# A change to a kernel

A Trainium2 kernel in raw Bass. Each change is traced through the code before it is run; then its result is given, and at the end why.

## The inputs

From the reference program:

~~~python
D_MODEL = 1024
BATCH = 1
SEQ = 256
DEPTH = 2
PLE_DIM = 256
EPS = 1e-6
CHUNK = 64
ROPE_THETA = 10000.0
RET_HEADS = 4
RET_DK = 128
RET_DV = 256
RET_QK = RET_HEADS * RET_DK
RET_V = RET_HEADS * RET_DV
GDN_HEADS = 8
GDN_DK = 128
GDN_DV = 128
GDN_QK = GDN_HEADS * GDN_DK
GDN_V = GDN_HEADS * GDN_DV
GDN_CONV_DIM = 2 * GDN_QK + GDN_V
CONV_WIDTH = 4
D_FF = 2816
N_EXPERTS = 8
TOP_K = 2
D_FF_EXPERT = 1408
N_DENSE = (DEPTH + 1) // 2
N_MOE = DEPTH // 2
OFF_RQ = RET_QK
OFF_RK = OFF_RQ + RET_QK
OFF_RV = OFF_RK + RET_V
OFF_RG = OFF_RV + RET_V
OFF_GQKV = OFF_RG + GDN_CONV_DIM
OFF_GZ = OFF_GQKV + GDN_V
OFF_GA = OFF_GZ + GDN_HEADS
OFF_GB = OFF_GA + GDN_HEADS
OFF_MG_RET = OFF_GB + D_MODEL
D_IN = OFF_MG_RET + D_MODEL
SPLIT_IDX = (OFF_RQ, OFF_RK, OFF_RV, OFF_RG, OFF_GQKV, OFF_GZ, OFF_GA, OFF_GB, OFF_MG_RET)
N_MIXERS = 2
N_A_LAYERS = (DEPTH + 1) // 2
N_B_LAYERS = DEPTH // 2
HG_EXPAND = 128
HG_HEADS = D_MODEL // HG_EXPAND
HG_KDIM = HG_EXPAND
HG_CHUNK = 32
def setup_inputs(seed=0):
    out = dict(first_inputs(seed))
    for name, value in second_inputs(seed + 1).items():
        if name != "x":
            out[name + "_2"] = value
    return out
def setup_inputs(seed=0):
    import zlib
    import numpy as np
    out = dict(_drawn_inputs(seed))
    spreads = {}
    factors = {'norm_ple': 8.0}
    for name, (base, spread) in spreads.items():
        noise = np.random.default_rng([zlib.crc32(name.encode()), seed]).standard_normal(out[name].shape)
        drawn = base * np.exp(spread * noise) if base else spread * noise
        out[name] = jnp.asarray(drawn.astype(out[name].dtype))
    for name, factor in factors.items():
        out[name] = (out[name] * factor).astype(out[name].dtype)
    return out
~~~

## The kernel

This version passes the check below. Parts that the changes do not touch are left out, as marked.

~~~python
from contextlib import ExitStack
import numpy as np
import concourse.bass as bass
from concourse import mybir
F32 = mybir.dt.float32
U32 = mybir.dt.uint32
I32 = mybir.dt.int32
ALU = mybir.AluOpType
ACT = mybir.ActivationFunctionType
AX = mybir.AxisListType.X
P = 128
T = 256
# ... lines 13 to 15 left out
DEPTH = 2
EPS = 1e-6
RET_H = 4
GH = 8
HALF = 4
# ... lines 21 to 57 left out
    half = 64
# ... lines 59 to 76 left out
def host_layout(x):
# ... lines 78 to 83 left out
    for l in range(DEPTH):
# ... lines 85 to 90 left out
        b[f"alog{l}"] = np.broadcast_to(x["a_log"][l][None, :], (P, GH))
        b[f"dtb{l}"] = np.broadcast_to(x["dt_bias"][l][None, :], (P, GH))
# ... lines 93 to 100 left out
def build(nc, columns, ins, out, unit_freed):
    ctx = ExitStack()
    with ctx:
# ... lines 104 to 115 left out
        work = sb("work", [P, 26 * 1024])
# ... lines 117 to 163 left out
        v_beta, dec_arg, dec_exp, dec_mask, kb_out, a_out = (
            sem(n) for n in ("v_beta", "dec_arg", "dec_exp", "dec_mask", "kb_out", "a_out"))
# ... lines 166 to 314 left out
        full_at, bank_at = {}, {}
        current = [None]
        def tick(s_, by=1):
            ticks[id(s_)] = ticks.get(id(s_), 0) + by
            last[0] = (s_, ticks[id(s_)])
            if s_ is psum_full:
                full_at[current[0]] = last[0]
# ... lines 322 to 332 left out
        def filled(name):
            full_at[name] = last[0]
        def full(eng, name):
            eng.wait_ge(*full_at[name])
# ... lines 337 to 376 left out
        def linear_t_tile(pe, acc, w, half, m, src, first=None):
# ... lines 378 to 483 left out
        def quad_snaps(act, slab, snaps, which=("P4", "P1", "P5", "P6")):
# ... lines 485 to 794 left out
        def rope_dve(dve, n, dst, sin, half, scale=None, ready=None):
# ... lines 796 to 870 left out
                    mm = pe.matmul(acc[:, 256:512], s[:, T:384], v[:, 1, :], start=False, stop=True)
                mm.then_inc(tick(psum_full), 1)
        def norm_sum_pe(pe, l, j, slot):
            pe.wait_ge(sq_out, 4 * l + j + 1)
            acc = take_unit(pe, f"nrm{l}{j}", slot)
            for i in range(2):
                mm = pe.matmul(acc[:, i * 512:(i + 1) * 512], ones, sq[j % 2][:, i * 512:(i + 1) * 512],
                               start=True, stop=True)
            mm.then_inc(tick(psum_full), 1)
        def decay_pe(pe, l, slot):
            acc = take_unit(pe, f"ab{l}", slot)
            wab = col(f"wab{l}").rearrange("p (k c) -> p k c", c=16)
            for t in range(TT):
                for k in range(KT):
                    mm = pe.matmul(acc[:, t * 16:(t + 1) * 16], uT[:, k, t * P:(t + 1) * P], wab[:, k, :],
                                   start=(k == 0), stop=(k == KT - 1))
            mm.then_inc(tick(psum_full), 1)
        def mixer_tail_pe(pe, l):
            s = [(slot_of[f"rets1{l}"] + 1 + i) % 4 for i in range(4)]
            beside = s[0:2]
            retention_pe(pe, l, ("o0", "s2"), beside)
            for what, phase in quad_phases_pe(pe, f"gq{l}", False, slots=(s[2], s[3])):
                phase()
                if what in RET_BESIDE:
                    retention_pe(pe, l, (RET_BESIDE[what],), beside)
            for what, phase in quad_phases_pe(pe, f"gk{l}", False, slots=(s[0], s[1])):
                phase()
                if what == "P6":
                    norm_sum_pe(pe, l, 0, s[2])
            for what, phase in quad_phases_pe(pe, f"gv{l}", False, slots=(s[2], s[3])):
                phase()
                if what == "P4":
                    norm_sum_pe(pe, l, 1, s[0])
                if what == "P6":
                    norm_sum_pe(pe, l, 2, s[1])
            for what, phase in quad_phases_pe(pe, f"gz{l}", True, slots=(s[0], s[1])):
                phase()
                if what == "P4":
                    decay_pe(pe, l, s[3])
                if what == "P5":
                    norm_sum_pe(pe, l, 3, s[2])
            next_slot[0] = s[2]
            pe.wait_ge(conv_out, 6 * l + 6)
            for t in range(TT):
                acc = take_unit(pe, f"v{l}{t}")
                for n in range(GH):
                    mm = pe.transpose(acc[:, n * P:(n + 1) * P], cv[:, 16 + n, t * P:(t + 1) * P], ident)
                mm.then_inc(tick(psum_full), 1)
            pe.wait_ge(g_ready, l + 1)
            acc = take_unit(pe, f"gc{l}")
            g0, g1 = gbeta[:, :, 0], gbeta[:, :, 1]
            pe.matmul(acc[:, 0:GH], triu, g0, start=True, stop=True)
            pe.matmul(acc[:, GH:2 * GH], ones, g0, start=True, stop=False)
            mm = pe.matmul(acc[:, GH:2 * GH], triu, g1, start=False, stop=True)
            mm.then_inc(tick(psum_full), 1)
            turn_pe(pe, f"oret{l}", o_ret)
            next_slot[0], ring_pairs[0] = 0, 3
            for half in range(2):
                solve_pe(pe, l, half)
            next_slot[0], ring_pairs[0] = 0, 4
            halves_pe(pe, f"ogdn{l}", o_gdn, gdn_lo, l + 1, f"brgdn{l}", f"brgdn{l}", oT)
            for j in range(2):
                linear_t(pe, f"wo{l}", f"wo{l}{j}", merged, early=bool(j),
                         ready=lambda half: pe.wait_ge(merged_out, 4 * l + 3 + half))
        BESIDE = (("mgret", 0), ("brret", 0), ("mgret", 1), ("brret", 1), ("mggdn", 0), ("mggdn", 1))
        beside_slab = [None]
        def beside_pe(pe, l, i):
            name, j = BESIDE[i // 8]
            part, m = i // 4 % 2, i % 4
            unit = f"{name}{l}{j}"
            src = oT if name == "brret" else uT
            if name == "brret" and i % 16 == 8 and j == 0:
                pe.wait_ge(t_by_dve, turned(f"oret{l}"))
                pe.wait_ge(t_by_act, turned(f"oret{l}"))
            if i % 8 == 0:
                take_unit(pe, unit, 3)
            if m == 0:
                beside_slab[0] = take_slab(pe, f"{name}{l}")
            mm = linear_t_tile(pe, ps[slot_of[unit]], beside_slab[0], part, m, src)
            if m == 3:
# ... lines 951 to 956 stand in the diff
                acc = take_unit(pe, f"sp{l}{n}")
                b = bc[n % 2]
                pe.matmul(acc[:, 0:T], b[:, 0, :], triu_ones, start=True, stop=False)
                pe.matmul(acc[:, P:T], b[:, 1, :], triu, start=False, stop=True)
                pe.matmul(acc[:, 512:640], b[:, 2, :], ident, start=True, stop=True)
                pe.matmul(acc[:, 640:768], b[:, 3, :], ident, start=True, stop=True).then_inc(tick(psum_full), 1)
            def gram(n):
                i = l * GH + n
                pe.wait_ge(kb_out, i + 1)
                acc = take_unit(pe, f"gr{l}{n}")
                k, q = cv[:, 8 + n, :], cv[:, n, :]
                pe.matmul(acc[:, 0:T], k[:, 0:P], kb[n % 2], start=True, stop=True)
                pe.matmul(acc[:, T:384], k[:, P:T], kb[n % 2][:, P:T], start=True, stop=True)
                pe.matmul(acc[:, 512:768], k[:, 0:P], q, start=True, stop=True)
                pe.matmul(acc[:, 768:896], k[:, P:T], q[:, P:T], start=True, stop=True).then_inc(tick(psum_full), 1)
# ... lines 972 to 982 stand in the diff
                beside_pe(pe, l, 24 * half + i)
            s = 2 * l + half
            pe.wait_ge(x_out, 13 * s + 1)
            acc = take_unit(pe, f"x0{l}{half}")
            for i in range(8):
                mm = pe.transpose(acc[:, i * P:(i + 1) * P], XT[:, i, :], ident)
            mm.then_inc(tick(psum_full), 1)
            for lev in range(1, 7):
                pe.wait_ge(c_out, 7 * s + lev + 1)
                pe.wait_ge(x_out, 13 * s + 2 * lev)
                acc = take_unit(pe, f"m{lev}{l}{half}")
                for i in range(8):
                    mm = pe.matmul(acc[:, i * P:(i + 1) * P], CT[:, i, :], X[:, i, :], start=True, stop=True)
                mm.then_inc(tick(psum_full), 1)
                beside_pe(pe, l, 24 * half + 10 + 2 * lev)
                pe.wait_ge(m_out, 6 * s + lev)
                if lev < 6:
                    acc = take_unit(pe, f"p{lev}{l}{half}")
                    for i in range(8):
                        mm = pe.matmul(acc[:, i * P:(i + 1) * P], XT[:, i, :], MS[:, i, :], start=True, stop=True)
                    mm.then_inc(tick(psum_full), 1)
                acc = take_unit(pe, f"q{lev}{l}{half}")
                for i in range(8):
                    mm = pe.matmul(acc[:, i * P:(i + 1) * P], MS[:, i, :], XT[:, i, :], start=True, stop=True)
                mm.then_inc(tick(psum_full), 1)
                beside_pe(pe, l, 24 * half + 11 + 2 * lev)
            pe.wait_ge(x_out, 13 * s + 13)
            acc = take_unit(pe, f"u1{l}{half}")
            for i in range(HALF):
# ... lines 1012 to 1028 stand in the diff
                c = slice(i * P, (i + 1) * P)
                c2 = slice(512 + i * P, 512 + (i + 1) * P)
                pe.matmul(acc[:, c], QK[:, i, 0:P], U1[:, c], start=True, stop=True)
                pe.matmul(acc[:, c2], QK[:, i, P:T], U1[:, c], start=True, stop=False)
                mm = pe.matmul(acc[:, c2], QK[:, i, T:384], U2[:, c], start=False, stop=True)
            mm.then_inc(tick(psum_full), 1)
        def mixer_act(act, l):
            if l == 0:
                norm_act(act, "mix0")
                act.wait_ge(rest_in, 16)
            for j in range(2):
                rope_act(act, 2 * l + j, f"rqk{l}{j}")
            quad_snaps(act, f"rv{l}", snap_buffers(8))
            quad_snaps(act, f"rg{l}", snap_buffers(8))
            quad_done(act, f"rg{l}")
            act.activation(o_ret, o_ret, ACT.Silu).then_inc(tick(ret_g), 1)
            gq, gk, gv, gz = f"gq{l}", f"gk{l}", f"gv{l}", f"gz{l}"
            conv_snaps = snap_buffers(24)
            act.wait_ge(rope_out, 2 * l + 2)
            quad_snaps(act, gq, conv_snaps)
            conv_tap_act(act, l, 0, gq)
            conv_tap_act(act, l, 1, gq)
            conv_snaps = snap_buffers(0)
            quad_snaps(act, gk, conv_snaps, ("P4", "P1"))
            conv_silu(act, l, 0)
            square_act(act, l, 0)
            quad_snaps(act, gk, conv_snaps, ("P5", "P6"))
            conv_silu(act, l, 1)
            square_act(act, l, 1)
            root_act(act, l, 0)
            conv_tap_act(act, l, 2, gk)
            conv_tap_act(act, l, 3, gk)
            quad_snaps(act, gv, conv_snaps, ("P4", "P1"))
            root_act(act, l, 1)
            conv_silu(act, l, 2)
            square_act(act, l, 2)
            quad_snaps(act, gv, conv_snaps, ("P5", "P6"))
            root_act(act, l, 2)
            conv_silu(act, l, 3)
            square_act(act, l, 3)
            conv_tap_act(act, l, 4, gv)
            conv_tap_act(act, l, 5, gv)
            quad_snaps(act, gz, conv_snaps, ("P4",))
            act.activation(nea, col(f"alog{l}"), ACT.Exp).then_inc(tick(ab_abs), 1)
            quad_snaps(act, gz, conv_snaps, ("P1",))
            conv_silu(act, l, 4)
            act.wait_ge(ab_x, l + 1)
            astep(act, act.activation(gab, gx, ACT.Abs))
            astep(act, act.activation(gab2, gab, ACT.Exp, scale=-1.0))
            act.activation(gab, gab2, ACT.Ln, bias=1.0).then_inc(tick(ab_soft), 1)
            acc = full(act, f"ab{l}")
            act.activation(gbeta[:, :, 2:4], acc[:, 0:32].rearrange("p (t c) -> p c t", t=TT)[:, 8:16, :], ACT.Sigmoid).then_inc(tick(ab_soft), 1)
            quad_snaps(act, gz, conv_snaps, ("P5", "P6"))
            root_act(act, l, 3)
            conv_silu(act, l, 5)
            quad_done(act, gz)
            act.activation(o_gdn, o_gdn, ACT.Silu).then_inc(tick(gz_out), 1)
# ... lines 1086 to 1095 stand in the diff
                    unit = f"m{lev}{l}{half}"
                    i_ = act.activation(MS.rearrange("p n c -> p (n c)"), full(act, unit)[:, :], ACT.Copy)
                    i_.then_inc(tick(m_out), 1)
                    free(unit)
                    if half == 1 and lev == 2:
                        merge_gate_act(act, l, "gdn", 0)
                merge_gate_act(act, l, ("ret", "gdn")[half], 1)
                for j, u in enumerate((U1, U2)):
                    unit = f"u{j + 1}{l}{half}"
# ... lines 1105 to 1110 stand in the diff
            unit = f"mg{br}{l}{j}"
            acc = full(act, unit)
            if br == "ret" and j == 1:
                act.wait_ge(merged_out, 4 * l + 1)
            act.activation(sg[2 * (br == "gdn") + j], acc[:, :], ACT.Sigmoid).then_inc(tick(sig_out), 1)
            free(unit)
        def last_tap_act(act, l, j, src):
            w = col(f"conv{l}")
            for a in range(4):
                i_ = act.activation(cacc[j % 2][:, a, :], src[:, a, :], ACT.Copy,
                                    scale=w[:, (4 * j + a) * 4 + 3:(4 * j + a) * 4 + 4])
            return i_
        def conv_tap_act(act, l, j, slab):
            n = 6 * l + j
            if j >= 2:
                act.wait_ge(conv_acc, n - 1)
                act.wait_ge(conv_out, n - 1)
            act.wait_ge(q_out, 4 * quad_no[slab] + 2 * (j % 2) + 2)
            last_tap_act(act, l, j, cin[j % 2][:, :, 3:259]).then_inc(tick(conv_in, 2), 2)
        def conv_silu(act, l, j):
            act.wait_ge(conv_acc, 6 * l + j + 1)
            act.activation(cv[:, 4 * j:4 * j + 4, :], cacc[j % 2], ACT.Silu).then_inc(tick(conv_out), 1)
        def square_act(act, l, j):
            act.wait_ge(conv_out, 6 * l + j + 1)
            if j >= 2:
                act.wait_ge(*full_at[f"nrm{l}{j - 2}"])
            act.activation(sq[j % 2], cv[:, 4 * j:4 * j + 4, :].rearrange("p a t -> p (a t)"), ACT.Square).then_inc(tick(sq_out), 1)
        def root_act(act, l, j):
            unit = f"nrm{l}{j}"
            acc = full(act, unit)
            if 4 * l + j >= 1:
                act.wait_ge(qk_norm, 4 * l + j)
            i_ = act.activation(root, acc[:, :], ACT.Ln, bias=eps)
            astep(act, i_)
            free(unit)
            act.activation(root, root, ACT.Exp, scale=-0.5).then_inc(tick(nrm_root), 1)
        def mixer_dve(dve, l):
            if l == 0:
                raw_dve(dve, "mix0", 0, KT)
                for i in range(3):
                    sq_dve(dve, "mix0", i)
            spread_dve(dve, f"mix{l}")
            for half in range(2):
                dve.wait_ge(slab_used, raw_used[f"mix{l}"] - 1 + half)
                rescale_dve(dve, 4 * half, 4 * half + 4)
            if l == 0:
                dve.wait_ge(rest_in, 16)
            token_quad_dve(dve, f"mix{l}")
            rope_dve(dve, 2 * l, qk_ret[:, 0:1024], col("sin1"), 64, rbs)
            for part in range(4):
                quad_sums_dve(dve, f"rv{l}", part)
            rope_dve(dve, 2 * l + 1, qk_ret[:, 1024:2048], col("sin1"), 64)
            for which in ("11", "12", "21"):
                quad_add_dve(dve, f"rv{l}", which, snap_buffers(8), v_ret)
            quad_add_dve(dve, f"rv{l}", "22", snap_buffers(8), v_ret)
            dve.wait_ge(q_out, 4 * (quad_no[f"rv{l}"] + 1))
            dve.nop().then_inc(tick(ret_v), 1)
            for part in range(4):
                quad_sums_dve(dve, f"rg{l}", part)
            quad_add_dve(dve, f"rg{l}", "11", snap_buffers(8), o_ret)
            def retention(what):
                n = int(what[1])
                unit = f"ret{what}{l}"
                acc = full(dve, unit)
                if what[0] == "s":
                    i_ = dve.tensor_tensor(s_ret[n % 2], acc[:, 0:384], col(f"ret{n}"), ALU.mult)
                    i_.then_inc(tick(ret_s), 1)
                    free(unit)
                    return
                for t in range(TT):
                    i_ = dve.bn_stats(bst[:, 6 * t:6 * t + 6], acc[:, t * 256:(t + 1) * 256])
                dstep(dve, i_)
                for t in range(TT):
                    i_ = dve.bn_aggr(bag[:, 2 * t:2 * t + 2], bst[:, 6 * t:6 * t + 6])
                dstep(dve, i_)
                for t in range(TT):
                    i_ = dve.tensor_scalar(brs[:, t:t + 1], bag[:, 2 * t + 1:2 * t + 2], EPS, None, ALU.add)
                i_.then_inc(tick(ret_var), 1)
                dve.wait_ge(ret_rs, 4 * l + n + 1)
                for t in range(TT):
# ... lines 1191 to 1260 left out
            dve.tensor_tensor(g2(gx), ga, col(f"dtb{l}").unsqueeze(1).broadcast_to([P, TT, GH]), ALU.add).then_inc(tick(ab_x), 1)
# ... lines 1262 to 1266 left out
            dve.wait_ge(ab_soft, 2 * l + 2)
            i_ = dve.scalar_tensor_tensor(gx, gx, 0.0, gab, ALU.max, ALU.add)
            dstep(dve, i_)
            free(f"ab{l}")
            i_ = dve.scalar_tensor_tensor(gbeta[:, :, 0:2].rearrange("p c t -> p t c"), g2(gx), -1.0,
                                     nea.unsqueeze(1).broadcast_to([P, TT, GH]), ALU.mult, ALU.mult)
            i_.then_inc(tick(g_ready), 1)
            dve.wait_ge(g_ready, l + 1)
            unit_norm(2)
            conv_taps(5)
            add(gz, "11", "12")
            unit_norm(3)
            add(gz, "21", "22")
            for t in range(TT):
                unit = f"v{l}{t}"
                acc = full(dve, unit)
                i_ = dve.tensor_tensor(vb[:, t, :].rearrange("p (n c) -> p n c", c=P), acc[:, :].rearrange("p (n c) -> p n c", c=P),
                                       gbeta[:, :, 2 + t].unsqueeze(2).broadcast_to([P, GH, P]), ALU.mult)
                i_.then_inc(tick(v_beta), 1)
                free(unit)
            unit = f"gc{l}"
            i_ = dve.tensor_copy(gcn, full(dve, unit)[:, 0:16])
            dstep(dve, i_)
            free(unit)
            turn_dve(dve, f"oret{l}", oT, col(f"ret_gn{l}"))
            for half in range(2):
                solve_dve(dve, l, half)
            turn_hi_dve(dve, f"ogdn{l}", oT, col(f"gdn_gn{l}").broadcast_to([P, KT]))
            for j in range(2):
                merge_dve(dve, l, "gdn", j)
            if l == 0:
                dve.wait_ge(merged_out, 4)
                for part in range(2):
                    sums_dve(dve, "ffn0", 0, 0, part)
            add_h(dve, [f"wo{l}{j}" for j in range(2)], f"ffn{l}")
        def merge_dve(dve, l, br, j):
            unit = f"br{br}{l}{j}"
            i = 4 * l + 2 * (br == "gdn") + j
            acc = full(dve, unit)
            dve.wait_ge(sig_out, i + 1)
            if i:
                dve.wait_ge(merged_out, i)
            m = merged[:, 4 * j:4 * j + 4, :].rearrange("p k t -> p (k t)")
            gate = sg[2 * (br == "gdn") + j]
            if br == "ret":
                dve.tensor_tensor(m, acc[:, :], gate, ALU.mult).then_inc(tick(merged_out), 1)
                free(unit)
            else:
                dstep(dve, dve.tensor_tensor(btmp, acc[:, :], gate, ALU.mult))
                free(unit)
                dve.tensor_tensor(m, m, btmp, ALU.add).then_inc(tick(merged_out), 1)
        def add_h(dve, units, following):
            for i, (a, b) in enumerate(PARTS):
                unit = units[a // 4]
                if i == 1:
                    dve.wait_ge(*bank_at[unit])
                    acc = ps[slot_of[unit]]
                else:
                    acc = full(dve, unit)
                hh = flat8(h)[:, a * T:b * T]
                dve.tensor_tensor(hh, hh, acc[:, (a % 4) * T:(a % 4 + b - a) * T], ALU.add).then_inc(tick(h_new), 1)
                if i in (0, 3):
                    free(unit)
                if i == 0 and following in RAW_ORDER:
                    raw_dve(dve, following, 0, 4)
                if i < 2:
                    sq_dve(dve, following, i)
            if following == "ffn1":
                raw_dve(dve, following, 4, KT)
            sq_dve(dve, following, 2)
            if following in RAW_ORDER and following != "ffn1":
                raw_dve(dve, following, 4, KT)
        def solve_dve(dve, l, half):
            s = 2 * l + half
            h0 = half * HALF
            def decay(n):
                unit = f"sp{l}{n}"
                acc = full(dve, unit)
                d = dec[n % 2]
                dve.tensor_scalar(d[:, 0:T], acc[:, 0:T], gcn[:, n:n + 1], 0.0, ALU.subtract, ALU.min)
# ... lines 1347 to 1355 stand in the diff
                dve.wait_ge(dec_mask, 2 * (l * GH + n) + 2)
# ... lines 1357 to 1362 stand in the diff
            idb = ident.unsqueeze(1).broadcast_to([P, 8, P])
            dve.tensor_tensor(XT, idb, CT, ALU.subtract).then_inc(tick(x_out), 1)
            unit = f"x0{l}{half}"
            i_ = dve.tensor_copy(X.rearrange("p n c -> p (n c)"), full(dve, unit)[:, :])
            i_.then_inc(tick(x_out), 1)
            free(unit)
            xf, xtf = X.rearrange("p n c -> p (n c)"), XT.rearrange("p n c -> p (n c)")
            for lev in range(1, 7):
                if lev < 6:
                    unit = f"p{lev}{l}{half}"
                    acc = full(dve, unit)
                    i_ = dve.tensor_tensor(xf, xf, acc[:, :], ALU.subtract)
                    i_.then_inc(tick(x_out), 1)
                    free(unit)
                unit = f"q{lev}{l}{half}"
                acc = full(dve, unit)
                i_ = dve.tensor_tensor(xtf, xtf, acc[:, :], ALU.subtract)
                i_.then_inc(tick(x_out), 1)
# ... lines 1381 to 1392 stand in the diff
            head_norm_dve(dve, s, f"o{l}{half}", o, hsqr)
            dve.nop().then_inc(tick(nat_ready if half else gdn_lo), 1)
        def head_norm_dve(dve, n, unit, gated, hsqr):
            dve.wait_ge(hn_sq, n + 1)
            dstep(dve, dve.tensor_reduce(hsum[:, 0:8], hsqr.rearrange("p (n c) -> p n c", c=P), AX, ALU.add))
            dve.tensor_scalar(hms[:, 0:8], hsum[:, 0:8], 1.0 / P, EPS, ALU.mult, ALU.add).then_inc(tick(hn_ms), 1)
            dve.wait_ge(hn_rs, n + 1)
            acc = full(dve, unit)
            i_ = dve.tensor_tensor(hsqr.rearrange("p (n c) -> p n c", c=P), acc[:, :].rearrange("p (n c) -> p n c", c=P),
                                   hrs[:, 0:8].unsqueeze(2).broadcast_to([P, 8, P]), ALU.mult)
            dstep(dve, i_)
            free(unit)
            src = hsqr.rearrange("p (t n c) -> p t n c", n=4, c=P) if len(gated.shape) == 4 else hsqr.rearrange("p (n c) -> p n c", c=P)
            dstep(dve, dve.tensor_tensor(gated, gated, src, ALU.mult))
        def head_norm_pool(pool, n):
            pool.wait_ge(hn_ms, n + 1)
            pool.tensor_tensor(hrs[:, 0:8], hms[:, 0:8], mhalf[:, 0:8], ALU.pow).then_inc(tick(hn_rs), 1)
        def heads_pool(pool, n, k0, k1):
            pool.wait_ge(hn_ms, n + 1)
            pool.tensor_tensor(hrs[:, k0:k1], hms[:, k0:k1], mhalf[:, k0:k1], ALU.pow).then_inc(tick(hn_rs), 1)
        def mixer_pool(pool, l):
            stat_pool(pool, f"mix{l}")
            if l == 0:
                pool.wait_ge(rest_in, 16)
            for j in range(2):
                rope_pool(pool, 2 * l + j, qk_ret[:, j * 1024:(j + 1) * 1024], col("cos1"))
            for n in range(RET_H):
                pool.wait_ge(ret_var, 4 * l + n + 1)
                pool.tensor_tensor(brs, brs, mhalf[:, 0:2], ALU.pow).then_inc(tick(ret_rs), 1)
            pool.wait_ge(g_ready, l + 1)
            def spread(n):
                if l * GH + n >= 2:
                    pool.wait_ge(kb_out, l * GH + n - 1)
                pool.tensor_copy(bc[n % 2], gbeta[:, n, :].unsqueeze(2).broadcast_to([P, 4, P])).then_inc(tick(ab_bc), 1)
            spread(0)
            for half in range(2):
                s = 2 * l + half
# ... lines 1430 to 1442 stand in the diff
                        pool.wait_ge(x_out, 13 * s + 1)
                    if lev >= 2:
                        pool.wait_ge(m_out, 6 * s + lev - 1)
                    m = col(f"mg{lev}").unsqueeze(1).broadcast_to([P, HALF, P])
                    pool.tensor_tensor(CT[:, 0:HALF, :], AT[:, :, 0:P], m, ALU.mult)
# ... lines 1448 to 1454 stand in the diff
        gbc = area(4, TT * 3 * P).rearrange("p (t r c) -> p t r c", t=TT, c=P)
        FFNS = [("ffn0", DENSE_E), ("ffn1", EXPERTS), ("sffn0", DENSE_E), ("sffn1", DENSE_E)]
        N_WIDE = 3
        w_sums = [area(17 + 2 * k, 2048) for k in range(4)]
        def quad_area(name):
            if name == "ffn1":
                return area(12, 1024), area(13, 512), area(4, 512), area(13.5, 512), area(15.25, 512)
            return area(6, 1024), area(5.5, 512), area(7, 512), area(7.5, 512), area(8, 512)
        hid_all = area(0, DENSE_T * T).rearrange("p (a t) -> p a t", t=T)
        def hid_of(name, e, g):
            if name == "ffn1":
                return hid[g][:, 0:GROUPS[g], :]
            t0 = e * FE + sum(GROUPS[:g])
            return hid_all[:, t0:t0 + GROUPS[g], :]
        def token_sums(name):
            x = area(10, 2048) if name == "ffn1" else xn.rearrange("p t d -> p (t d)")
            return [x[:, 512 * i:512 * (i + 1)].rearrange("p (k t) -> p k t", t=P) for i in range(4)]
        QUAD0 = {"ffn0": 0, "ffn1": 6, "sffn0": 6 + 3 * N_WIDE, "sffn1": 12 + 3 * N_WIDE}
        WIDE = {name_: N_WIDE if name_ == "ffn1" else e_ for name_, e_ in FFNS}
        C_PHASES, SNAPS, QUADS = 7, 4, 3
        def quad_slabs(name, e, g):
            m0 = ffn_at[name][0] + (unit_slab(N_WIDE, ("up", e, g)) if name == "ffn1" else 4 * (3 * e + g))
            return {q: m0 + i for i, q in enumerate(("g0", "u0", "u1", "g1"))}
        def quad_order(name, e, g):
            first = ("P1", "P2", "P4") if name != "ffn1" and e + g == 0 else ("P1", "P4", "P2")
            return first + ("P6", "P5", "P7", "P3")
        def slab_view(m, w):
            return ring[:, m % R, 0:4 * w].rearrange("p (k c) -> p k c", c=w)
        def quad_up_pe(pe, name, e, g):
            G, n, w = QUAD0[name] + 3 * e + g, GROUPS[g], GROUPS[g] * P
            at = quad_slabs(name, e, g)
            gate_bank, up_bank = ffn_at[name][1][0:2]
            a, b, c, d = gate_bank[:, 0:512], gate_bank[:, 512:1024], up_bank[:, 0:512], up_bank[:, 512:1024]
            lo = [uT[:, 0:4, t * P:(t + 1) * P] for t in range(TT)]
            hi = [uT[:, 4:8, t * P:(t + 1) * P] for t in range(TT)]
            T1, T2, T3, T4 = token_sums(name)
            S1, S2, S3, S4 = (s_[:, 0:4 * w].rearrange("p (k c) -> p k c", c=w) for s_ in w_sums)
            first = e + g == 0
            def product(acc, weights, x, start, u0=None, freed_slabs=0):
                for m in range(n):
                    for k in range(4):
                        if u0 is not None and m == 0:
                            u_wait(pe, name, u0 + k)
                        mm = pe.matmul(acc[:, m * P:(m + 1) * P], weights[:, k, m * P:(m + 1) * P], x[:, k, :],
                                       start=(start and m == 0 and k == 0), stop=True, skip_group_check=True)
                        if freed_slabs and m == 0 and k == 0:
                            mm.then_inc(tick(slab_used, freed_slabs), freed_slabs)
                mm.then_inc(tick(up_phase), 1)
            for what in quad_order(name, e, g):
                if what == "P1":
                    if not first:
                        pe.wait_ge(quad_out, QUADS * G - 1)
                    slab_wait(pe, at["g0"])
                    product(a, slab_view(at["g0"], w), lo[0], True, 0 if first else None)
                elif what == "P2":
                    slab_wait(pe, at["g1"])
                    product(b, slab_view(at["g1"], w), hi[0], True, 4 if first else None)
                elif what == "P4":
                    if first:
                        pe.wait_ge(t_sum, 1 + [f for f, _ in FFNS].index(name))
                    slab_wait(pe, at["u1"])
                    product(d, slab_view(at["u1"], w), T4, True)
                elif what == "P6":
                    pe.wait_ge(w_sum, 2 * G + 2)
                    pe.wait_ge(snap_out, SNAPS * G + 1)
                    product(a, S2, T2, False, None, 4)
                elif what == "P5":
                    if not first:
                        pe.wait_ge(quad_out, QUADS * G)
                    product(c, S1, T1, True)
                elif what == "P7":
                    pe.wait_ge(snap_out, SNAPS * G + 3)
                    product(a, S3, T3, False)
                else:
                    pe.wait_ge(snap_out, SNAPS * G + 4)
                    product(c, S4, hi[1], False)
        def quad_up_act(act, name, e, g):
            G, n = QUAD0[name] + 3 * e + g, GROUPS[g] * P
            gate_bank, up_bank = ffn_at[name][1][0:2]
            a, c, d = gate_bank[:, 0:512], up_bank[:, 0:512], up_bank[:, 512:1024]
# ... lines 1535 to 1607 left out
        def quad_loop_dve(dve, name, e_count):
            groups = [(e, g) for e in range(e_count) for g in range(3)]
            for i, (e, g) in enumerate(groups):
                following = groups[i + 1] if i + 1 < len(groups) else None
                early = following is not None and e + g == 0
                quad_up_dve(dve, name, e, g, (lambda: sums_dve(dve, name, *following, 0)) if early else None)
                if following is not None:
                    if not early:
                        sums_dve(dve, name, *following, 0)
                    sums_dve(dve, name, *following, 1)
# ... lines 1618 to 1759 left out
        def ffn_dve(dve, name, gain, shift=None):
# ... lines 1761 to 1772 left out
            for i, (e, g) in enumerate(groups):
# ... lines 1774 to 1777 left out
                following = groups[i + 1]
                quad_up_dve(dve, name, e, g, lambda: sums_dve(dve, name, *following, 0), lambda: sums_dve(dve, name, *following, 1))
# ... lines 1780 to 1876 left out
        def moe_pe(pe):
# ... lines 1878 to 2009 left out
            full_at["ffn1y0"] = (y_part, ticks[id(y_part)] - 1)
            bank_at["ffn1y1"] = (y_part, ticks[id(y_part)])
            full_at["ffn1y1"] = (put_done, len(CAPS))
# ... lines 2013 to 2017 left out
        def moe_act(act):
# ... lines 2019 to 2037 left out
            for k in range(0, KT, 2):
                act.wait_ge(*full_at[f"pick{k}"])
                act.activation(picked[:, k, :], bank[k // 2 % 2][:, 0:N_PICK], ACT.Copy).then_inc(tick(pick_act), 1)
            act.wait_ge(*full_at["put1"])
# ... lines 2042 to 2054 left out
        def moe_dve(dve):
# ... lines 2056 to 2098 left out
            dve.wait_ge(*full_at["rows1"])
# ... lines 2100 to 2124 left out
            for k in range(1, KT, 2):
                dve.wait_ge(*full_at[f"pick{k}"])
                dve.tensor_copy(picked[:, k, :], bank[k // 2 % 2][:, 512:512 + N_PICK]).then_inc(tick(pick_dve), 1)
            for i in (2, 3, 4):
                if i != 3:
                    dve.wait_ge(*full_at[f"put{3 if i == 2 else 4}"])
# ... lines 2131 to 2180 left out
        def ple_act(act, l):
# ... lines 2182 to 2184 left out
            following = "final" if l == DEPTH - 1 else f"mix{l + 1}"
# ... lines 2186 to 2201 left out
            def square(i):
                a, b = PARTS[i]
                h_wait(act, following, i)
                sq_act(act, following, i, flat8(h)[:, a * T:b * T])
            for what, i in ((gate, 0), (square, 0), (gate, 1), (square, 1), (gate, 2), (gate, 3), (square, 2), (square, 3)):
                what(i)
        def ple_dve(dve, l):
# ... lines 2209 to 2212 left out
            following = "final" if l == DEPTH - 1 else f"mix{l + 1}"
            if following == "final":
# ... lines 2215 to 2220 left out
            for i, (a, b) in enumerate(PARTS):
# ... lines 2222 to 2225 left out
                if i == 0 and following in RAW_ORDER:
                    dve.wait_ge(slab_used, raw_used[f"ple{l}"] + 1)
                    raw_dve(dve, following, 0, 4)
                if i < 2 and following != "final":
                    sq_dve(dve, following, i)
            if following != "final":
                sq_dve(dve, following, 2)
            if following in RAW_ORDER:
                raw_dve(dve, following, 4, KT)
# ... lines 2235 to 2329 left out
        def post_dve(dve, name, following):
# ... lines 2331 to 2344 left out
            if following is not None:
                n, sqb = SQ_ORDER.index(following), flat8(squares(following))
# ... lines 2347 to 2360 left out
        S = [area(k, 1024).rearrange("p (n c) -> p n c", c=P) for k in (20, 2, 3, 4, 5, 14, 15, 21)]
# ... lines 2362 to 2364 left out
        lasts = small_tile(GH * NC).rearrange("p (n c) -> p n c", c=NC)
# ... lines 2366 to 2369 left out
        def hgrn_pe(pe):
# ... lines 2371 to 2375 left out
            for t in range(TT):
                acc = take_unit(pe, f"kn{t}")
                for n in range(GH):
                    mm = pe.transpose(acc[:, n * P:(n + 1) * P], ke[:, n, t * P:(t + 1) * P], ident)
                mm.then_inc(tick(psum_full), 1)
            for t in range(TT):
                acc = take_unit(pe, f"ha{t}")
                for n in range(GH):
# ... lines 2384 to 2388 left out
            def grow_state(c):
                t, r = c // 4, HG_C * (c % 4)
                acc_u = take_unit(pe, f"hu{c}", 2 + c % 2)
                for n in range(GH):
# ... lines 2393 to 2395 left out
            def within(t):
                pe.wait_ge(hg_a, t + 1)
                acc = take_unit(pe, f"ho{t}", t)
                for n in range(GH):
                    pe.matmul(acc[:, n * P:(n + 1) * P], aT[:, t, n, :], hv[:, t, n * P:(n + 1) * P],
                              start=(n % 4 == 0), stop=True, skip_group_check=True)
            def across(c0, c1):
# ... lines 2403 to 2405 left out
                for n in range(GH):
# ... lines 2407 to 2460 left out
        def hgrn_dve(dve):
# ... lines 2462 to 2517 left out
            for t in range(TT):
                unit = f"ha{t}"
                acc = full(dve, unit)
                m = col("hg").bitcast(U32).unsqueeze(1).broadcast_to([P, GH, P])
                dve.copy_predicated(aT[:, t], m, acc[:, :].rearrange("p (n c) -> p n c", c=P)).then_inc(tick(hg_a), 1)
                free(unit)
            def state(c):
# ... lines 2525 to 2532 left out
                dstep(dve, dve.tensor_tensor(s_tmp, S[c], lasts[:, :, c:c + 1].broadcast_to([P, GH, P]), ALU.mult))
# ... lines 2534 to 2536 left out
            def head_sums(n, t, h0, h1):
                k = hcol[n]
                dve.wait_ge(hn_sq, n + 1)
                dstep(dve, dve.tensor_reduce(hsum[:, k:k + h1 - h0], hsq2[t][:, h0 * P:h1 * P].rearrange("p (n c) -> p n c", c=P), AX, ALU.add))
                dve.tensor_scalar(hms[:, k:k + h1 - h0], hsum[:, k:k + h1 - h0], 1.0 / P, EPS, ALU.mult, ALU.add).then_inc(tick(hn_ms), 1)
            def head_gate(n, t, h0, h1, ready):
# ... lines 2543 to 2545 left out
                heads = lambda x: x[:, h0 * P:h1 * P].rearrange("p (n c) -> p n c", c=P)
                i_ = dve.tensor_tensor(heads(hsq2[t]), heads(acc), hrs[:, k:k + h1 - h0].unsqueeze(2).broadcast_to([P, h1 - h0, P]), ALU.mult)
                dstep(dve, i_)
                if h1 == GH:
                    free(f"ho{t}")
                dve.wait_ge(hg_gt, 1)
                i_ = dve.tensor_tensor(hg[:, t, h0 * P:h1 * P], hg[:, t, h0 * P:h1 * P], hsq2[t][:, h0 * P:h1 * P], ALU.mult)
# ... lines 2553 to 2557 left out
            head_sums(4, 0, 0, GH)
            state(NC - 2)
            head_gate(4, 0, 0, GH, None)
            head_sums(5, 1, 0, HALF)
            head_sums(6, 1, HALF, GH)
            head_gate(5, 1, 0, HALF, hg_lo)
            head_gate(6, 1, HALF, GH, nat_ready)
# ... lines 2565 to 2568 left out
        PAIRS = GH // 2
# ... lines 2570 to 2972 left out
~~~

## The check

Each version is built for the chip and then run in the instruction-level simulator with its race detector on. The run must end, and the outputs must be finite and agree with the reference within bounds. A version can fail by a data race, a semaphore race, a deadlock, NaN or inf, wrong values, a read of memory that it has not written, or a refusal by the build. The simulator fills memory that was never written with NaN and refuses most reads of bytes that still belong to an earlier tile. The race detector takes semaphore waits and drains, with what follows from them, as order. Queue order serves between TensorE's matmuls and transposes, except in the row-tile case below; on another engine it does not order a compute instruction's write after an earlier compute instruction's read, whatever the distance. It also counts as data races, when nothing orders them, two engines on one PSUM bank and 32-partition quadrant, reads included; two matmuls from different row tiles of one tiling mode into one bank and quadrant; and two Pool instructions in which different Q7 cores both read or both write the same 16 partitions, the cores being counted from each operand's start partition. A wait on an engine's compute instruction covers its earlier compute instructions. Most reads of SBUF or PSUM bytes last written under another tensor's name are refused, padding included.

## Change 1, to the kernel above

~~~diff
--- before.py
+++ after.py
@@ -951,6 +951,7 @@
                 mm.then_inc(tick(slab_used), 1)
                 filled(unit)
         def solve_pe(pe, l, half):
+            following = HALF
             def spread(n):
                 i = l * GH + n
                 pe.wait_ge(ab_bc, i + 1)
@@ -972,11 +973,13 @@
             if half == 0:
                 pe.wait_ge(qk_norm, 4 * l + 4)
             h0 = half * HALF
-            spread(h0)
+            if half == 0:
+                spread(h0)
             for n in range(h0, h0 + HALF):
-                if n + 1 < h0 + HALF:
+                if n + 1 < h0 + HALF and n != following:
                     spread(n + 1)
-                gram(n)
+                if n != following:
+                    gram(n)
                 for i in range(2):
                     beside_pe(pe, l, 24 * half + 2 * (n - h0) + i)
             for i in range(8, 12):
@@ -1012,17 +1015,23 @@
                 mm = pe.matmul(acc[:, i * P:(i + 1) * P], XT[:, i, :], vb[:, 0, (h0 + i) * P:(h0 + i + 1) * P],
                                start=True, stop=True)
             mm.then_inc(tick(psum_full), 1)
+            if half == 0:
+                spread(following)
             pe.wait_ge(u_out, 2 * s + 1)
             acc = take_unit(pe, f"r{l}{half}")
             for i in range(HALF):
                 mm = pe.matmul(acc[:, i * P:(i + 1) * P], AT[:, i, P:T], U1[:, i * P:(i + 1) * P], start=True, stop=True)
             mm.then_inc(tick(psum_full), 1)
+            if half == 0:
+                spread(following + 1)
             pe.wait_ge(r_out, s + 1)
             acc = take_unit(pe, f"u2{l}{half}")
             for i in range(HALF):
                 mm = pe.matmul(acc[:, i * P:(i + 1) * P], XT[:, HALF + i, :], vb[:, 1, (h0 + i) * P:(h0 + i + 1) * P],
                                start=True, stop=True)
             mm.then_inc(tick(psum_full), 1)
+            if half == 0:
+                gram(following)
             pe.wait_ge(u_out, 2 * s + 2)
             acc = take_unit(pe, f"o{l}{half}")
             for i in range(HALF):
@@ -1086,10 +1095,11 @@
             turn_act(act, f"oret{l}", oT, col(f"ret_gn{l}"))
             for half in range(2):
                 s = 2 * l + half
-                for n in range(half * HALF, half * HALF + HALF):
-                    i = l * GH + n
-                    act.wait_ge(dec_arg, i + 1)
+                def decay_exp(n):
+                    act.wait_ge(dec_arg, l * GH + n + 1)
                     act.activation(dec[n % 2], dec[n % 2], ACT.Exp).then_inc(tick(dec_exp), 1)
+                for n in range(half * (HALF + 2), half * HALF + HALF):
+                    decay_exp(n)
                 if half == 0:
                     merge_gate_act(act, l, "ret", 0)
                 for lev in range(1, 7):
@@ -1105,6 +1115,8 @@
                     i_ = act.activation(u, full(act, unit)[:, 0:512], ACT.Copy)
                     i_.then_inc(tick(u_out), 1)
                     free(unit)
+                    if half == 0:
+                        decay_exp(HALF + j)
                 act.activation(hsqr, full(act, f"o{l}{half}")[:, :], ACT.Square).then_inc(tick(hn_sq), 1)
             turn_lo_act(act, f"ogdn{l}", oT, col(f"gdn_gn{l}").broadcast_to([P, KT]))
         def merge_gate_act(act, l, br, j):
@@ -1347,9 +1359,10 @@
                 dve.tensor_scalar(d[:, T:384], acc[:, P:T], gcn[:, GH + n:GH + n + 1], 0.0, ALU.subtract, ALU.min).then_inc(tick(dec_arg), 1)
                 dve.tensor_tensor(kb[n % 2], cv[:, 8 + n, :], acc[:, 512:768], ALU.mult).then_inc(tick(kb_out), 1)
                 free(unit)
-            decay(h0)
+            if half == 0:
+                decay(h0)
             for n in range(h0, h0 + HALF):
-                if n + 1 < h0 + HALF:
+                if n + 1 < h0 + HALF and n != HALF:
                     decay(n + 1)
                 unit = f"gr{l}{n}"
                 acc = full(dve, unit)
@@ -1357,6 +1370,8 @@
                 dve.tensor_tensor(AT[:, n - h0, :], acc[:, 0:384], decS[n % 2], ALU.mult).then_inc(tick(a_out), 1)
                 dve.tensor_tensor(QK[:, n - h0, :], acc[:, 512:896], decI[n % 2], ALU.mult).then_inc(tick(a_out), 1)
                 free(unit)
+                if n == HALF:
+                    solve_norm_dve(dve, l, 0)
             if half == 1:
                 merge_dve(dve, l, "ret", 1)
             dve.wait_ge(c_out, 7 * s + 1)
@@ -1381,12 +1396,20 @@
                 free(unit)
                 if half == 0 and lev == 2:
                     merge_dve(dve, l, "ret", 0)
+            if half == 0:
+                decay(HALF)
             unit = f"r{l}{half}"
             acc = full(dve, unit)
             v = vb[:, 1, half * 512:(half + 1) * 512]
             i_ = dve.tensor_tensor(v, v, acc[:, 0:512], ALU.subtract)
             i_.then_inc(tick(r_out), 1)
             free(unit)
+            if half == 0:
+                decay(HALF + 1)
+            else:
+                solve_norm_dve(dve, l, 1)
+        def solve_norm_dve(dve, l, half):
+            s = 2 * l + half
             o = o_gdn[:, :, half * 512:(half + 1) * 512].rearrange("p t (n c) -> p t n c", c=P)
             if half == 0:
                 dve.wait_ge(gz_out, l + 1)
@@ -1430,13 +1453,15 @@
                 h0 = half * HALF
                 for n in range(h0, h0 + HALF):
                     i = l * GH + n
-                    if n + 1 < h0 + HALF:
+                    if n + 1 < h0 + HALF and n != HALF:
                         spread(n + 1)
                     pool.wait_ge(dec_exp, i + 1)
                     if i >= 2:
                         pool.wait_ge(a_out, 2 * (i - 1))
                     pool.tensor_tensor(decI[n % 2], dec[n % 2], col("mI"), ALU.mult).then_inc(tick(dec_mask), 1)
                     pool.tensor_tensor(decS[n % 2], dec[n % 2], col("mS"), ALU.mult).then_inc(tick(dec_mask), 1)
+                    if n == HALF:
+                        head_norm_pool(pool, 2 * l)
                 pool.wait_ge(a_out, 2 * (l * GH + h0 + HALF))
                 for lev in range(7):
                     if lev == 1:
@@ -1448,7 +1473,9 @@
                     pool.tensor_tensor(CT[:, HALF:8, :], AT[:, :, T:384], m, ALU.mult).then_inc(tick(c_out), 1)
                 if half == 0:
                     spread(HALF)
-                head_norm_pool(pool, s)
+                    spread(HALF + 1)
+                else:
+                    head_norm_pool(pool, s)
         sil = area(16, 1024)
         hid = [area(k, 1024).rearrange("p (a t) -> p a t", a=4) for k in range(3)]
         gateb = area(3, 3 * T).rearrange("p (e t) -> p e t", t=T)
~~~

### Trace

1. The hunks, in order.
- `solve_pe`: new name `following = HALF`, which is 4.
- `solve_pe` head loop: `spread(h0)` runs only in half 0; at n = 4 both `spread(5)` and `gram(4)` are skipped.
- `solve_pe` tail of half 0: `spread(4)` after unit `u1`, `spread(5)` after `r`, `gram(4)` after `u2` and before `o`. Touches the PSUM ring, `ab_bc`, `kb_out`, `psum_full`.
- `mixer_act`: `decay_exp(n)` over `range(half * 6, half * 4 + 4)`; `dec`, `dec_arg`, `dec_exp`.
- `mixer_act`: `decay_exp(4 + j)` after each `U` copy of half 0.
- `solve_dve`: `decay(h0)` only in half 0; `decay(5)` skipped at n = 4.
- `solve_dve`: the head norm of half 0 moves behind the `AT` and `QK` writes of n = 4.
- `solve_dve` tail: `decay(4)` before `r`, `decay(5)` after; new function `solve_norm_dve`.
- `mixer_pool`: `spread(5)` skipped at n = 4; `head_norm_pool(pool, 2 * l)` after the masks of n = 4.
- `mixer_pool` tail: `spread(4)`, `spread(5)` in half 0; the norm only in half 1.

2. Counts, l = 0. ScalarE runs `range(0, 4)`, then 4 and 5, then `range(6, 8)`: `dec_exp` goes 1 to 8 in head order. VectorE runs decay 0, 1, 2, 3, then 4, 5, then 6 at n = 5 and 7 at n = 6, so `dec_arg` and `kb_out` also go 1 to 8. Pool spreads 0 to 3, then 4, 5, then 6 and 7. TensorE spreads and grams every head once, in rising order. All waits of the form `i + 1` keep their meaning. `hn_ms`, `hn_rs` and `hn_sq` still count s + 1, and `head_norm_pool(pool, 2 * l)` is s of half 0. No instruction has a new SBUF operand or engine.

3. PSUM ring. `ring_pairs[0] = 3` during the solve. The bodies of `take_unit` and `free` are left out. With three slots in rotation, each unit follows the one three places earlier. The new order is `q5, m6, q6, u1, sp4, r, sp5, u2, gr4, o, sp6, gr5, sp7, gr6, gr7`.
- `sp4` follows `m6`, freed by ScalarE; `r` follows `q6`, freed by VectorE before `decay(4)`.
- `sp5` follows `u1`, freed after the `U1` copy.
- `u2` follows `sp4`, freed in `decay(4)`; `gr4` follows `r`; `o` follows `sp5`, freed in `decay(5)`.
- `sp6` follows `u2`; `gr5` follows `gr4`; `sp7` follows `o`, freed in `head_norm_dve`.

4. Is there a cycle? Queues around the seam, l = 0:
- TensorE: `u1, sp4` (`ab_bc` 5), `r` (`u_out` 1), `sp5` (`ab_bc` 6), `u2` (`r_out` 1), `gr4` (`kb_out` 5), `o` (`u_out` 2), `sp6` (`ab_bc` 7).
- ScalarE: `U1`, exp 4 (`dec_arg` 5), `U2`, exp 5 (`dec_arg` 6), Square of `o`, exp 6, exp 7.
- VectorE: decay 4, `r`, decay 5, `gr4` (`dec_mask` 10), norm 0 (`hn_sq` 1, `hn_rs` 1), decay 6.
- Pool: spread 4 (`kb_out` 3), spread 5 (`kb_out` 4), masks 4 (`dec_exp` 5, `a_out` 6), norm (`hn_ms` 1), spread 6 (`kb_out` 5).

Pool's two spreads need only heads 2 and 3, long done. Exp 4 needs decay 4, which needs `sp4`, which needs none of ScalarE's later work. Exp 5 needs decay 5, which needs `sp5`, issued before `u2`. Spread 6 stands behind the Pool norm, which needs `hn_ms`, then `hn_sq`, then `o`; `o` precedes `sp6` on TensorE. `sp7` needs norm 0, which precedes decay 7 on VectorE. Every wait points backwards, so no deadlock arises here.

5. Double buffers with earlier writes. `bc[1]` for head 5: `pool.wait_ge(kb_out, l * GH + n - 1)` is 4, raised by decay 3 after `full` of `sp03`, whose matmuls read `bc[1]`. `bc[0]` for head 4 has the wait at 3 likewise. `dec[0]` and `dec[1]` in decay 4 and 5 were last read by Pool's masks of heads 2 and 3; VectorE passed `dec_mask` 6 and 8 in half 0. `kb[0]` and `kb[1]` were read by `gram(2)` and `gram(3)`, covered by `full` of `gr02` and `gr03`. `decI[0]` and `decS[0]` at n = 4 wait for `a_out` 6, the two reads of head 2. At the last trip, n = 7, `a_out` 12 covers head 5. The definitions of `dec`, `kb`, `bc`, `U1`, `U2` and `hsqr` are left out, so overlap among them cannot be examined.

6. `AT[:, 0, :]` is rewritten at n = 4. Its TensorE reader is unit `r`: `pe.matmul(..., AT[:, i, P:T], U1[...])`. Unit `r` is issued before `gr4`, and `acc = full(dve, unit)` on `gr04` covers the earlier matmuls; the Trainium skill, TensorE: Matmul & The Clock Gate, states that matmuls start and end in program order. Pool's reads of `AT` in levels 0 to 6 precede its `dec_mask` 10, for which VectorE waits. Both readers are ordered.

7. `QK[:, 0, :]` is rewritten at n = 4 by `dve.tensor_tensor(QK[:, n - h0, :], acc[:, 512:896], decI[n % 2], ALU.mult)` with n − h0 = 0. Its reader is unit `o` of half 0: `pe.matmul(acc[:, c], QK[:, i, 0:P], U1[:, c], ...)`, `QK[:, i, P:T]` and `QK[:, i, T:384]` with i = 0. Is the write ordered after those reads? Before the change `gram(4)` came after `o`, so the `psum_full` value of `gr04` covered them. Now `gram(following)` stands before `acc = take_unit(pe, f"o{l}{half}")`, and the value of `gr04` is one below that of `o00`.

8. The other waits ahead of the write:
- decay 5 waits for `sp05`, earlier still.
- `dve.wait_ge(dec_mask, 10)` follows from Pool's `dec_exp` 5, `a_out` 6 and `kb_out` 4. Exp 4 sits on ScalarE before the `U2` copy, while `o` waits for `u_out` 2, so this chain ends before `o` can start.
- `dve.wait_ge(hn_sq, n + 1)` and `full(dve, unit)` on `o00` are in `solve_norm_dve(dve, l, 0)`, which is called after the write and after `free(unit)`.

In the opposite direction, `o` waits for `u_out` 2 and for the release of `sp05`; neither follows from `a_out` 10. The VectorE write of head 4's scores and the TensorE reads of head 0's scores touch the same bytes with no order either way. The Trainium skill, Trainium Architecture — The Big Picture, states that the engines run independently and are ordered only through semaphores. This is a data race in layer 0.

9. Remaining places. `QK[:, 1, :]` at n = 5 waits for `gr05`, issued after `o`, and is safe. `hsqr` is squared again in half 1 after `full` of `o01`, which follows from `x_out` increments that VectorE makes after norm 0. Bank sharing on `o00`: VectorE reads it only after `hn_sq` 1, raised by ScalarE's Square. The side units in slot 3 keep their order: i = 24 takes `brret01` after ScalarE's gate of `mgret01`, which precedes the `U` copies. `gdn_lo` is still raised once per layer, and `halves_pe` comes after both halves.

10. Weighing. Counts, ring order and the double buffers hold, and no cycle was found. The fault of steps 7 and 8 is a missing order that exists on every schedule, at the seam between the halves of layer 0. If the write lands first, head 0's output also becomes wrong, but the detector meets the unordered pair during the run, before outputs are compared. The forecast is a data race on `QK[:, 0, :]` between VectorE's write for head 4 and TensorE's reads in unit `o00`.

Verdict before the run: it fails with a data race (chance of passing: 4 in 100).

### Result

The version failed with a data race.

~~~text
RaceCondition: Single-core race (core 0)
WRITE(work) without proper synchronization with prior op READ(work) which is PE instruction #865, but this WRITE is only synchronized with PE instructions through #864.
Prior Instruction I-1128 :  PE Matmult wait:S[kb_out]>=6 out=[dt.float32@ps2_set:[[1024, 128], [1, 128]]] in=[dt.float32@work_set+24320:[[26624, 128], [1, 128]], dt.float32@work_set+16384:[[26624, 128], [1, 128]]] start_tensor_calc=True stop_tensor_calc=True tile_size=(128, 128) tile_position=(0, 0) 
Current Instruction I-13045 : DVE TensorTensor out=[dt.float32@work_set+16384:[[26624, 128], [1, 384]]] in=[dt.float32@ps1_set+512:[[1024, 128], [1, 384]], dt.float32@work_set+21248:[[26624, 128], [1, 384]]] op=AluOpType.mult  update:S[a_out]++1
~~~

## Trying a fix

Steps 7 and 8 found this: PE #865 is the first matmul of `o00`, reading `QK[:, 0, :]` at work+16384; #864 closes `gr04`. A repair that keeps head 4's scores in `QK[:, 0, :]` must order the `QK` write after `o00`; a wait there keeps `gram(following)` early, which moving it would not.

~~~diff
--- before.py
+++ after.py
@@ -1369,4 +1369,6 @@
                 dve.wait_ge(dec_mask, 2 * (l * GH + n) + 2)
                 dve.tensor_tensor(AT[:, n - h0, :], acc[:, 0:384], decS[n % 2], ALU.mult).then_inc(tick(a_out), 1)
+                if n == HALF:
+                    dve.wait_ge(*full_at[f"o{l}0"])
                 dve.tensor_tensor(QK[:, n - h0, :], acc[:, 512:896], decI[n % 2], ALU.mult).then_inc(tick(a_out), 1)
                 free(unit)
~~~

The wait takes the `psum_full` count of `o00`, whose last matmul follows every read of `QK[:, 0, :]`. No cycle arises: `o00` needs `u_out` 2 and `kb_out` 6, and VectorE's parts of both precede this wait. Counts and ring order stay the same, and `gr05` already follows `o00`. What remains is a second fault hidden behind the first, for example an overlap of `hsqr` with `dec` or `kb`, whose definitions are left out. Chance of passing: 86 in 100.

The patched version passed the check.

The run confirms that the wait orders the `QK` write after unit `o00` and that no further fault shows in the check; the patched version was not run on a chip. It cures the fault: the wait adds the missing order on these bytes. `gram(following)` and the `AT` write stay early. Given up is only the chance for the `QK` write and the release of `gr04` to come before `o00` ends.

## Why change 1 failed

The check's rule decides: semaphore waits and drains, with what follows from them, count as order, so a write needs such a chain from every earlier read of its bytes on another engine. Before the change, `full(dve, unit)` on `gr04` gave it, since `gram(4)` came after `o`; the wait on `o00` in the head norm of half 0 also stood before the write. The change took away both. A chip would be exposed too (not run): head 4's scores could replace head 0's before `o` reads them.

The trace in hindsight. Steps 7 and 8 decided it, and their conclusion holds: no wait ahead of the `QK[:, 0, :]` write reached `o00`. One clause of step 8 says too much: exp 4 is ordered ahead of `o`, but Pool's masks that raise `dec_mask` 10 may end later, so that chain need not end before `o` can start. It still does not cover `o`. Step 3 rested on the left-out `take_unit` and `free`, and step 5 left buffer overlap open. The patched version keeps the same unit order and buffers and passes, so for the checker neither hid a second fault that outlasts the added wait, and the run bears out the absence of a cycle in step 4. The `wait:S[kb_out]>=6` on the read is likely the release of `sp05` that step 3 assigned to `o`.

To carry over. When an instruction on which another engine waits, here the end of a TensorE unit, is moved earlier in its queue, list the buffers that the waiting engine writes after that wait. Check that the reads of them which it has now overtaken are still ordered before those writes by another wait, directly or through a chain. Make the same check when a wait is moved behind a write.
